# A change to a kernel

A Trainium2 kernel in raw Bass. Each change is traced through the code before it is run; then its result is given, and at the end why.

## The inputs

From the reference program:

~~~python
D_MODEL = 1024
BATCH = 1
SEQ = 256
DEPTH = 1
D_PLE = 256
RWKV_WIDTH = D_MODEL // 2
RWKV_HEAD = 64
RWKV_HEADS = RWKV_WIDTH // RWKV_HEAD
DECAY_LORA = 64
AAA_LORA = 64
GATE_LORA = 128
GN_EPS = RWKV_HEAD * 1e-5
DIFF_WIDTH = D_MODEL // 2
DIFF_HEADS = 4
DIFF_HEAD_DIM = DIFF_WIDTH // DIFF_HEADS // 2
SUBLN_EPS = 1e-5
Q_BLOCK = 128
D_FF = 4 * D_MODEL
NORM_EPS = 1e-6
RWKV_COLS = 3 * RWKV_WIDTH + DECAY_LORA + AAA_LORA + GATE_LORA
ATTN_COLS = 3 * DIFF_WIDTH
GATE_COLS = 2 * D_MODEL
IN_COLS = RWKV_COLS + ATTN_COLS + GATE_COLS
DEPTH_2 = 2
HEAD_DIM = 64
N_HEADS = D_MODEL // HEAD_DIM
D_MIX = N_HEADS * HEAD_DIM
H_A = N_HEADS // 2
H_B = N_HEADS - H_A
H_C = N_HEADS // 2
H_D = N_HEADS - H_C
D_FF_2 = 256 * ((8 * D_MODEL + 3 * 256 - 1) // (3 * 256))
FFN_RES_WEIGHT = 0.5
MOBA_BLOCK = 256
MOBA_TOPK = 3
MOBA_Q_BLOCK = 64
DILATED_BRANCHES = ((128, 1), (512, 4), (2048, 16))
ROPE_THETA = 10000.0
RMS_EPS = 1e-6
N_EVEN = (DEPTH_2 + 1) // 2
def setup_inputs(seed=0):
    out = dict(first_inputs(seed))
    for name, value in second_inputs(seed + 1).items():
        if name != "x":
            out[name + "_2"] = value
    return out
def setup_inputs(seed=0):
    import zlib
    import numpy as np
    out = dict(_drawn_inputs(seed))
    spreads = {}
    factors = {'rwkv_w2': 8.0,
     'rwkv_a0': 3.825,
     'rwkv_a2': 4.428,
     'rwkv_k_k': 7.146,
     'rwkv_k_a': 3.362,
     'rwkv_lnx_w': 3.559,
     'rwkv_lnx_b': 8.0,
     'lam_k1': 2.771,
     'lam_k2': 4.343,
     'norm_ple_g': 8.0,
     'norm_ffn1_2': 4.858,
     'norm_mix_2': 3.583,
     'g_q_b_2': 8.0,
     'g_k_b_2': 8.0,
     'b_f_2': 3.969,
     'g_q_c_2': 8.0,
     'g_k_c_2': 22.07,
     'g_q_d_2': 24.315,
     'g_k_d_2': 23.197,
     'norm_ffn2_2': 5.701}
    for name, (base, spread) in spreads.items():
        noise = np.random.default_rng([zlib.crc32(name.encode()), seed]).standard_normal(out[name].shape)
        drawn = base * np.exp(spread * noise) if base else spread * noise
        out[name] = jnp.asarray(drawn.astype(out[name].dtype))
    for name, factor in factors.items():
        out[name] = (out[name] * factor).astype(out[name].dtype)
    return out
~~~

## The kernel

This version passes the check below. Parts that the changes do not touch are left out, as marked.

~~~python
import math
from contextlib import ExitStack
import numpy as np
import concourse.bass as bass
from concourse import mybir
F = mybir.dt.float32
R = mybir.dt.float32r
ALU = mybir.AluOpType
ACT = mybir.ActivationFunctionType
AX = mybir.AxisListType
S = 256
D = 1024
EPS = 1e-6
BIG = -1.0e30
GAMMA = math.exp(-0.5)
LN_SHIFT = 30.0 * math.log(2.0)
LOWEST = -3.0e38
NRAW = 3
NSPL = 3
PIECE = 2048
FINE = 2
PAIRS = 4
CHUNK = 64
PART_AT = {"Q0": 0, "Q1": 512, "K0": 1024, "K1": 1536, "V0": 2048, "V1": 2560}
PARTS = (("Q1", "Q0", "K0", "K1", "V0", "V1"), ("Q1", "K1", "Q0", "V1", "K0", "V0"))
# ... lines 26 to 31 stand in the diff
    plan = []
    def cols(name, layer, kt, c0, n, w):
        for c in range(c0, c0 + n, w):
            plan.append((name, layer, 0, kt, c, w))
    def deep(name, layer, kt, c0, w=1024):
        per = PIECE // w
        for k in range(0, kt, per):
            plan.append((name, layer, k, per, c0, w))
    def into_x(name, layer, kt, turn=0):
        for k in range(turn, turn + kt - 4, 2):
            plan.append((name, layer, k % kt, 2, 0, 1024))
        for c in (0, 512):
            plan.append((name, layer, (turn + kt - 4) % kt, 4, c, 512))
    for c in RWKV_ORDER:
        cols("w_in", 0, 8, c, 256, 256)
    cols("w_in", 0, 8, 1792, 1024, 256)
    deep("w_in", 0, 8, 2816, 512)
    for c in range(3328, 5376, 512):
        deep("w_in", 0, 8, c, 512)
    cols("w_proj_b", 0, 4, 0, 1024, 512)
    cols("w_proj_a", 0, 4, 0, 1024, 512)
    into_x("w_out", 0, 8)
    cols("w_ff1", 0, 8, 0, 4096, 256)
    into_x("w_ff2", 0, 32)
    deep("w_ple", 0, 2, 0)
    for c in (0, 512):
        deep("w_ple_gate", 0, 8, c, 512)
    def ffn(n, layer):
        for c in range(0, 2816, 256):
            cols(f"ffn{n}_w_gate_2", layer, 8, c, 256, 256)
            cols(f"ffn{n}_w_up_2", layer, 8, c, 256, 256)
        into_x(f"ffn{n}_w_down_2", layer, 22)
    for layer in range(2):
        ffn(1, layer)
        for part in PARTS[layer]:
            name, c = ("w_in_ab_2", "w_in_cd_2")[layer], PART_AT[part]
            if layer == 0 and part in ("Q0", "K0"):
                cols(name, 0, 8, c, 512, 256)
            else:
                deep(name, 0, 8, c, 512)
        into_x("w_out_2", layer, 8, 4 * layer)
        ffn(2, layer)
    return plan
COLS = [("norm_mix_g", 8), ("rwkv_mu", 14), ("rwkv_w0", 4), ("rwkv_a0", 4), ("rwkv_k_k", 4), ("rwkv_k_a", 4),
        ("rwkv_r_k", 4), ("rwkv_lnx_w", 4), ("rwkv_lnx_b", 4), ("diff_subln_g", 1), ("norm_mlp_g", 8),
        ("norm_ple_g", 8), ("norm_ffn1_2", 16), ("norm_mix_2", 16), ("norm_ffn2_2", 16), ("final_norm_g", 8)]
def col_at():
    at, n = {}, 0
    for name, w in COLS:
        at[name] = n
        n += w
    return at, n
CONSTS = [("ident", 128), ("ones128", 128), ("eps", 8), ("over", 64), ("incl", 64), ("dgt", 64), ("dgn", 64), ("ofn", 64),
          ("eye", 64), ("fresh", 256), ("bones", 128),
          ("strict", 128), ("ntri", 128), ("nones", 128), ("caus", 384), ("dil", 384), ("ndist", 384), ("sel", 8),
          ("cos", 128), ("sin", 128)]
def const_at():
    at, n = {}, 0
    for name, w in CONSTS:
        at[name] = (n, w)
        n += w
    return at, n
def constants():
    at, n = const_at()
    c = np.zeros((128, n), np.float32)
    def put(name, a):
        o, w = at[name]
        c[:a.shape[0], o:o + w] = a.reshape(a.shape[0], w)
    p = np.arange(128)
    put("ident", np.eye(128))
    t, n = p[:, None] % 64, np.arange(64)[None, :]
    same = t // 16 == n // 16
    put("strict", p[:, None] < p[None, :])
    put("over", t < n)
    put("incl", t <= n)
    put("dgt", (t < n) & same)
    put("dgn", (t > n) & same)
    put("ofn", (t > n) & ~same)
    put("eye", t == n)
    put("fresh", np.tile(n + 0 * t > 0, (1, 4)))
# ... lines 112 to 135 left out
    at, n = {}, 0
    for name, w in SMALL:
        at[name] = (n, w)
# ... lines 139 to 150 left out
        self.at = {}
# ... lines 152 to 163 left out
def program(nc, ws, xin, pin, colsin, constin, smallin, rowin, out):
# ... lines 165 to 168 left out
    with ExitStack() as ctx:
# ... lines 170 to 404 left out
        due = {"pe": 0.0, "act": 0.0, "dve": 0.0}
# ... lines 406 to 413 left out
        def emit(kind, **fields):
            for eng in [k for k in fields if k in due]:
                cur[0] = max(cur[0], due[eng]) + fields.pop(eng)
                due[eng] = cur[0]
# ... lines 418 to 430 left out
        def split(i):
            while i not in lo_due:
                yield None
        def room(n):
            while len(idle_banks) < n:
# ... lines 436 to 467 left out
        def emit_wanted():
            while hi_next() and not weaving[0]:
                split_hi()
            while lo_next() and not weaving[0]:
                split_lo()
        def hi_track():
            while True:
                while not hi_next():
# ... lines 476 to 478 left out
        def lo_track():
            while True:
                while not lo_next():
# ... lines 482 to 632 left out
        def rows_into_x(name, layer, kts, src, needs, evac, nm, have=None, turn=0):
            def known(kt):
                while not have(kt):
# ... lines 636 to 787 left out
                emit("n_diag", dve=0.6, v=self.rstd, low=h_lo.n)
            def rows(self):
                sl = take()
                emit("n_rows", pe=0.5, dve=0.45, slot=sl, v_diag=self.at_diag)
                give(sl)
                self.done = True
            def h_needs(self, k, b=None):
                return (h_lo.sem, self.v[1 if b is None else b, k // 4])
        class FinalNorm(Norm):
            def __init__(self, gname):
                Norm.__init__(self, gname)
                f = CA["final_norm_g"]
                emit("f_gain", a=self.g, b=cols[:, f:f + 8], v=fin_v.add(), v_a=fin_a.add())
                self.v_row = fin_a.n
                self.g = st[:, 150:158]
            def stat(self, b, h):
                self.squares.append(x_squared.add())
                emit("f_stat", b=b, h=h, x=xt[b, h], v=x_squared.n)
            def gain(self, b, h):
                emit("f_sum", b=b, h=h, sq=self.squares[2 * h + b], row=self.v_row, v=fin_v.add())
            def follow(self, b, h, n, j):
                if (h, n) == (0, 0):
                    emit_hi(j)
                    emit_lo(j)
                elif (b, h) == (0, 0):
                    self.stat(0, 0)
                    self.gain(0, 0)
                elif (b, h, n) == (1, 0, 1):
                    emit_hi(j)
                    emit_lo(j)
                    self.stat(1, 0)
                    self.gain(1, 0)
                elif (b, h, n) == (1, 1, 0):
                    emit_hi(j)
                    self.part(0, 0)
                    self.part(1, 0)
                    emit_lo(j)
                    self.low(0, 0)
                    self.low(1, 0)
                elif (b, h) == (1, 1):
                    self.last_piece = j
            def finish(self):
                def a():
                    self.stat(0, 1)
                    self.stat(1, 1)
                    self.part(0, 1)
                def b():
                    self.part(1, 1)
                    self.low(0, 1)
                    self.low(1, 1)
                    self.gain(0, 1)
                    self.gain(1, 1)
                    self.roots()
                    emit_hi(self.last_piece)
                    self.diag()
                def c():
                    self.rows()
                    emit_lo(self.last_piece)
                return [a, b] + [nothing] * 4 + [c]
            def roots(self):
                self.rstd = rstd_ready.add()
                self.scale = emit("f_roots", sq=self.squares[-1], sums=fin_v.n, y1=fin_p.add(), v=self.rstd)["y1"]
                factors.add()
            def move(self):
                s = emit("f_move", y1=self.scale, x=[fin_v.add() for b in range(2)])
                for b in range(2):
                    xt[b, 0] = xt[b, 1] = (fin_v.sem, s["x"][b])
        def x_add(factor):
            def evac(sl, b, h):
                emit("x_add", dve=0.7, slot=sl, b=b, h=h, factor=factor[b], at=factors.n, x=xt[b, h])
                xt[b, h] = (free[sl.b], sl.n)
            return evac
        def straight(gen):
            cur[0] = 0.0
            for _ in gen:
                cur[0] = 0.0
        def weave(tracks, fill, pool=(), depth=0):
            pool = list(pool)
            live = []
            weaving[0] = True
# ... lines 868 to 875 stand in the diff
            begin(lo_track(), serves=True)
            for g in tracks:
                gen, lead = g if isinstance(g, tuple) else (g, 0.0)
                begin(gen, lead=lead)
            for g in fill:
                begin(g, True)
            dry = 0
            while pool or not all(x["serves"] for x in live):
                while pool and sum(x["pooled"] for x in live) < depth:
                    begin(pool.pop(0), pooled=True)
                ready = [x for x in live if not x["stuck"]]
                if not ready:
                    dry += 1
                    assert dry < 40, "the tracks wait for each other"
                    for x in live:
                        x["stuck"] = False
# ... lines 892 to 901 stand in the diff
                        x["t"] = cur[0]
                    for y in live:
                        if y["stuck"]:
                            y["t"] = max(y["t"], at)
                            y["stuck"] = False
                x["t"] = max(x["t"], besides)
                if x["eng"] == "end":
                    live.remove(x)
                elif x["eng"] is None:
                    x["eng"] = "pe"
                    x["stuck"] = len(script) == n
            weaving[0] = False
            emit_wanted()
        for j in range(NRAW):
            emit("raw", j=j)
        emit("table")
        nm = Norm("norm_mix_g", table=False)
        nm.part(0, 0)
        nm.part(1, 0)
        nm.low(0, 0)
        nm.low(1, 0)
        emit("first_hi")
        nm.part(0, 1)
        nm.part(1, 1)
        emit_hi(0)
        nm.low(0, 1)
        nm.low(1, 1)
        emit("first_lo")
        emit_lo(0)
        emit_hi(1)
        nm.stat(0, 0)
        nm.stat(1, 0)
        emit_lo(1)
        nm.stat(0, 1)
        nm.stat(1, 1)
        nm.root()
        nm.diag()
        emit_hi(2)
        emit_lo(2)
        emit("shift_prep")
        state = {}
        def have(n):
            while c_ready.n < n:
                yield None
        def rwkv_decays():
            yield from have(1)
            yield "act"
            rwkv_a.mark("lora_in")
            emit("lora_in", act=3.4)
            lora = []
            for c2 in range(2):
                yield "pe"
                yield from room(2)
                bw, ba = take(), take()
                emit("lora", pe=1.06, c2=c2, bw=bw, ba=ba)
                lora.append((bw, ba))
            for c2, (bw, ba) in enumerate(lora):
                yield "act"
                emit("lora_out", act=1.45, c2=c2, bw=bw, ba=ba)
                give(bw)
                give(ba)
            yield "dve"
            rwkv_v.mark("mid")
            emit("scan", dve=4.13, lora=[ba for _, ba in lora])
            yield "act"
            rwkv_a.mark("emid")
            emit("mid_exp", act=1.5)
            state["table"], state["ba"] = True, lora[-1][1]
            yield "dve"
            rwkv_v.mark("cc", "cx")
            emit("decay", dve=2.39)
            yield "act"
            rwkv_a.mark("ep", "xp", "in")
            emit("decay_exp", act=2.85)
            state["decays"] = True
        def rwkv_keys():
            yield from have(3)
            yield "act"
            rwkv_k.mark("sq0", "sq1", "kk0")
            emit("kk", act=3.2)
# ... lines 982 to 992 left out
            while "table" not in state:
# ... lines 994 to 1006 left out
            while "decays" not in state:
# ... lines 1008 to 1057 left out
        def rwkv_block(blk):
            while "ab" not in state:
# ... lines 1060 to 1074 left out
            def prods(*jobs, meet=None):
# ... lines 1076 to 1079 left out
                for n, (dst, l, r, plus, over) in enumerate(jobs):
                    if meet and blk == 1:
                        while ("met", meet, n) not in state:
                            yield None
                        sl, at = state["met", meet, n]
                    elif meet:
                        while ("parts", meet, 1) not in state:
# ... lines 1087 to 1134 left out
            while ("al", 1) not in state:
# ... lines 1136 to 1151 left out
            emit("fold", pe=0.6, slots=sls, blk=blk, at=at_[3], at_5=at_[5])
# ... lines 1153 to 1156 left out
            state["fold", blk] = sls[1]
# ... lines 1158 to 1160 left out
        def rwkv_chain():
            old = None
            for blk in range(2):
                while ("mats", blk) not in state:
                    yield None
                at_ = state["mats", blk]
                for q in range(2):
                    w = state["own", blk]
                    if old:
# ... lines 1170 to 1172 left out
                        emit("from_state", pe=0.65, slots=sls, blk=blk, q=q, n=2 * blk + q, old=old,
                             fold=state["fold", blk])
# ... lines 1175 to 1190 left out
        def rwkv_out(blk):
            while ("solved", blk) not in state:
# ... lines 1193 to 1244 left out
        def gates():
            while ("gn_root", 1) not in state or "d_root" not in state or ("gB", 1) not in state:
# ... lines 1247 to 1254 left out
        def diff():
            while "vd" not in state or "bonus" not in state:
# ... lines 1257 to 1275 left out
                exp_v = diff_a.n
                yield "dve"
                emit("d_mix", dve=1.77, exps=exp_v, v=diff_v.add())
                mix_v = diff_v.n
                yield "pe"
                yield from room(1)
                turn = take()
                emit("d_turn", pe=0.34, slot=turn, w=mix_v)
                yield "act"
                emit("d_turned", act=0.5, slot=turn)
                give(turn)
                yield "pe"
                yield from room(1)
                pv = take()
                emit("d_pv", pe=0.8, slot=pv, h=h, turn=turn)
                yield "dve"
                emit("d_pv_out", dve=0.45, act=0.4, slot=pv, v=diff_v.add())
                give(pv)
                yield "pe"
                yield from room(1)
                sl = take()
                emit("d_ss", pe=0.5, slot=sl, pv=pv)
                yield "act"
                emit("d_root", act=0.9, slot=sl, v=diff_a.add())
                if h == 3:
                    state["d_root"] = True
                give(sl)
                rs_v = diff_a.n
                yield "dve"
                emit("d_scale", dve=0.75, rs=rs_v, v=diff_v.add())
                o_v = diff_v.n
                yield "act"
                emit("d_hi", act=0.4, h=h, v=o_v, v_hi=diff_a.add())
                hi_v = diff_a.n
                yield "dve"
                emit("d_lo", dve=0.36, h=h, v_hi=hi_v, v=diff_v.add())
                state["ob_v"] = diff_v.n
            state["ob"] = pv
        to_shift = []
        early = []
        def shifts():
            for n in range(len(RWKV_ORDER)):
                while len(to_shift) <= n:
                    yield None
                p, c, sl, at = to_shift[n]
                yield "dve", at
                emit("shift", dve=0.55, slot=sl, c=c, i=p % 2)
                give(sl)
                yield "act"
                emit("shift_old", act=0.83, slot=sl, c=c, i=p % 2, v=c_part.add())
                yield "dve"
                emit("shift_add", dve=0.7, c=c, i=p % 2, v_part=c_part.n, v=c_ready.add())
        def mixers_fill(nm):
            for p, c in enumerate(RWKV_ORDER):
                def shift(sl, c, nxt, p=p):
                    early.append((p, c, sl, cur[0]))
                    if p == 1:
                        nm.rows()
                    if p:
                        to_shift.extend(early)
                        early.clear()
                    if nxt:
                        emit_lo(nxt)
                    return True
                if p == 0:
                    yield from first_piece(c, nm.h_needs, shift)
                else:
                    yield from cols_piece("w_in", 0, c, "h", nm.h_needs, shift)
            def dq(sl, c, nxt):
                emit("dqk", dve=0.7, slot=sl, n=(c - 1792) // 128)
                if nxt:
                    emit_lo(nxt)
                state["dk"] = sl
            for c in range(1792, 2816, 256):
                yield from cols_piece("w_in", 0, c, "h", nm.h_needs, dq)
            def vd(sl, b, h):
                emit("d_v", act=0.7, slot=sl, b=b, rstd=nm.rstd)
                state["dv"] = sl
            yield from rows_mat("w_in", 0, 8, 2816, 512, "h", nm.h_needs, vd)
            state["vd"] = True
            def gate_in(g, half):
                def evac(sl, b, h):
                    emit("gate_in", dve=0.7, slot=sl, g=g, b=b, half=half, rstd=nm.rstd)
                    state["g" + g, half] = sl
# ... lines 1360 to 1366 stand in the diff
            yield "pe"
            while "ob" not in state or "gates" not in state:
                yield None
            def pb(half):
                def evac(sl, b, h):
                    emit("pb", dve=0.7, slot=sl, b=b, half=half, sig=state["sig", "B", half])
                return evac
            for half in range(2):
                if half:
                    yield "pe"
                    while "oa" not in state:
                        yield None
                yield from rows_mat("w_proj_b", 0, 4, 512 * half, 512, "ob", lambda k, b: (diff_v.sem, state["ob_v"]),
                                    pb(half))
        weave([shifts(), rwkv_decays(), rwkv_keys(), (rwkv_chain(), LEAD), (rwkv_block(0), LEAD), (rwkv_block(1), LEAD),
               (rwkv_out(0), LEAD), (rwkv_out(1), LEAD), (diff(), LEAD + 2.0), gates()],
              [mixers_fill(nm)])
        m_at = {}
        merged = {}
        def pa(half):
            def evac(sl, b, h):
                emit("pa", slot=sl, b=b, half=half, sig=state["sig", "A", half], v=merge_v.add())
                merged[half, b] = merge_v.n
            return evac
        def m_turn(half, b):
            sl = take()
            emit("m_turn", slot=sl, b=b, half=half, v=merged[half, b], v_hi=merge_a.add())
            give(sl)
            m_at[half, b] = (free[sl.b], sl.n)
        def oa_needs(k, b):
            return (rwkv_v.sem, max(rwkv_v.at["oal0"], rwkv_v.at["oal1"]))
        straight(rows_mat("w_proj_a", 0, 4, 0, 512, "oa", oa_needs, pa(0)))
        m_turn(0, 0)
        spread(rows_mat("w_proj_a", 0, 4, 512, 512, "oa", oa_needs, pa(1)), [lambda: m_turn(0, 1)], 4)
        m_turn(1, 0)
        for b in range(2):
            for h in range(2):
                xt[b, h] = (x_in[b][h], 32)
        nm = Norm("norm_mlp_g", table=False)
        def last_turn():
            m_turn(1, 1)
            emit("x_again", last=m_at[1, 1])
        spread(rows_into_x("w_out", 0, 8, "m", lambda k, b: m_at[k // 4, b], x_add((1.0, 1.0)), nm), [last_turn], 4)
        emit("tail_in", x=xt[0, 0])
        f_at = {}
        r_at = {}
        def relu_half(sl, c, u):
            r_at[c, u] = second_half("relu", sl, c, u, f_at.get(c // 128 - 4))
        def relu(sl, c, nxt, other):
            n = c // 128
            emit("relu", slot=sl, other=other, n=n, halves=(r_at[c, 0], r_at[c, 1]), v_r=ff_v.add(), v_hi=ff_a.add(), v=ff_v.add())
            f_at[n] = f_at[n + 1] = ff_v.n
            if nxt:
                emit_lo(nxt)
        spread(wide_two([("w_ff1", 0, 0, relu_half, relu), ("w_ff1", 0, 256, relu_half, relu)], nm.h_needs), nm.finish())
        for c in range(512, 4096, 256):
            straight(wide_runs("w_ff1", 0, c, nm.h_needs, relu_half, relu))
        emit("p_split", v_hi=ple_a.add(), v=ple_v.add())
        p_v = ple_v.n
        plo_at = {}
        def ple(sl, b, h):
            emit("ple", slot=sl, b=b, h=h)
            plo_at[b, h] = sl
        nm = Norm("norm_ple_g", table=False)
        straight(rows_into_x("w_ff2", 0, 32, "s", lambda k, b: (ff_v.sem, f_at[k]), x_add(by_square), nm))
        spread(rows_mat("w_ple", 0, 2, 0, 1024, "p", lambda k, b: (ple_v.sem, p_v), ple), nm.finish(False))
        def ple_gate(sl, b, h):
            emit("ple_gate", slot=sl, b=b, h=h, rstd=gate_nm.rstd, plo=plo_at[b, h], x=xt[b, h], v=ple_v.add())
            xt[b, h] = (ple_v.sem, ple_v.n)
        gate_nm = nm
        nm = FinalNorm("norm_ffn1_2")
        straight(rows_by_half("w_ple_gate", 0, "h", gate_nm.h_needs, ple_gate, nm))
        def swiglu(n, layer, nm, nxt_nm):
            at_ = {}
            sig = {}
            halves = {}
            def gate_half(sl, c, u):
                halves["gate", c, u] = second_half("gate", sl, c, u, at_.get(c // 128 - 4))
            def up_half(sl, c, u):
                halves["up", c, u] = second_half("up", sl, c, u, at_.get(c // 128 - 4))
# ... lines 1447 to 1468 left out
        def attention(layer, nm, nxt_nm):
# ... lines 1470 to 1474 left out
            def finish():
                yield "pe", due["pe"] + 1.2
                nm.part(1, 1)
                nm.stat(1, 1)
                squared = due["act"]
# ... lines 1480 to 1512 left out
            def norms(j, count):
                for n in range(j, count, 2):
                    while len(todo) <= n or nm.rstd is None:
# ... lines 1516 to 1531 left out
            def forget():
# ... lines 1533 to 1538 left out
                while not nm.done:
# ... lines 1540 to 1572 left out
            def projections():
                for part in PARTS[layer]:
                    if part[0] == "V":
                        yield from rows_mat(wn, 0, 8, PART_AT[part], 512, "h", nm.h_needs, vv(int(part[1])))
                    elif layer == 0 and part[1] == "0":
                        while not nm.done:
# ... lines 1579 to 1586 left out
            def sticks(m):
# ... lines 1588 to 1600 left out
                while state.get(("sticks", e)) == "busy":
                    yield None
                before, state["sticks", e] = state.get(("sticks", e)), "busy"
# ... lines 1604 to 1650 left out
            def heads(m):
                n = (m + 4 * layer) % 8
                while n >= PAIRS and n - PAIRS not in over:
                    yield None
                while m not in q_at or m not in k_at or (layer == 1 and m < 4 and "forget" not in state):
# ... lines 1656 to 1658 left out
                while m // 4 not in v_at:
# ... lines 1660 to 1686 left out
        def tensor_program(e):
# ... lines 1688 to 1704 left out
            for s in script:
# ... lines 1706 to 1931 left out
                elif kind == "from_state":
# ... lines 1933 to 1935 left out
                    read_out(s["fold"])
# ... lines 1937 to 1949 left out
                elif kind == "fold":
# ... lines 1951 to 2130 left out
        def scalar_program(e):
# ... lines 2132 to 2143 left out
            for s in script:
# ... lines 2145 to 2318 left out
                elif kind == "gate_sig":
                    part = {"A": gA, "B": gB}[s["g"]][:, :, 512 * s["half"]:512 * s["half"] + 512]
# ... lines 2321 to 2332 left out
                    e.copy(half_to[s["to"]][s["j"]][:, s["u"], :], b2(sl)[:, 1, :]).then_inc(half_a.sem, 1)
# ... lines 2334 to 2430 left out
        def vector_program(e):
# ... lines 2432 to 2466 left out
            for s in script:
# ... lines 2468 to 2520 left out
                    e.wait_ge(factors.sem, s["at"])
# ... lines 2522 to 2749 left out
                elif kind == "gate_in":
# ... lines 2751 to 2753 left out
                    e.tensor_scalar({"A": gA, "B": gB}[s["g"]][:, b, o], banks[sl.b][:, :], rstd[b], None,
# ... lines 2755 to 3086 left out
~~~

## The check

Each version is built for the chip and then run in the instruction-level simulator with its race detector on. The run must end, and the outputs must be finite and agree with the reference within bounds. A version can fail by a data race, a semaphore race, a deadlock, NaN or inf, wrong values, a read of memory that it has not written, or a refusal by the build. The simulator fills memory that was never written with NaN and refuses most reads of bytes that still belong to an earlier tile.

## Change 1, to the kernel above

~~~diff
--- before.py
+++ after.py
@@ -26,6 +26,8 @@
 HANDOVER = 0.2
 LEAD = 10.0
 ROOT = 3.0
+ALONE = 1.4
+SWITCH = 0.1
 RWKV_ORDER = (1536, 512, 768, 0, 256, 1024, 1280)
 LN_EXP = "natural_log_exp_and_others"
 def stream_plan():
@@ -868,8 +870,15 @@
             def begin(gen, filler=False, pooled=False, serves=False, lead=0.0):
                 live.append({"gen": gen, "eng": "pe", "t": due["pe"], "fill": filler, "pooled": pooled, "serves": serves,
                              "lead": lead, "stuck": False})
+            streamed = [False]
             def when(x):
-                return max(due[x["eng"]], x["t"]) + (0.01 if x["fill"] else 0.0)
+                at = max(due[x["eng"]], x["t"])
+                if x["fill"]:
+                    return at + (0.01 if streamed[0] else SWITCH)
+                if x["eng"] == "pe" and streamed[0]:
+                    there = sum(y["eng"] == "pe" and not y["fill"] and not y["stuck"] and y["t"] <= due["pe"] for y in live)
+                    return at if there > 1 else max(due["pe"], x["t"] + ALONE)
+                return at
             def turn(x):
                 return (when(x), x["t"] - x["lead"])
             begin(hi_track(), serves=True)
@@ -892,10 +901,13 @@
                     continue
                 x = min(ready, key=turn)
                 n = len(script)
-                at = when(x)
+                at = max(due[x["eng"]], x["t"])
+                busy = due["pe"]
                 cur[0] = 0.0 if x["fill"] else x["t"]
                 told = next(x["gen"], "end")
                 x["eng"], besides = told if isinstance(told, tuple) else (told, 0.0)
+                if due["pe"] > busy:
+                    streamed[0] = x["fill"]
                 if len(script) > n:
                     dry = 0
                     if not x["fill"]:
@@ -1360,7 +1372,7 @@
                 return evac
             for g, c in (("A", 3328), ("B", 4352)):
                 yield "pe"
-                while g == "B" and ("fold", 1) not in state:
+                while g == "B" and (("fold", 0) not in state or ("fold", 1) not in state):
                     yield None
                 for half in range(2):
                     yield from rows_mat("w_in", 0, 8, c + 512 * half, 512, "h", nm.h_needs, gate_in(g, half))
~~~

### Trace

1. The diff, hunk by hunk.
- Hunk 1 adds the build-time constants `ALONE = 1.4` and `SWITCH = 0.1`. It touches no buffer.
- Hunk 2 adds the flag `streamed` and rewrites `when(x)`, the key by which `weave` picks the next track. It alters the order of entries in `script`, and so the order on the TensorE, ScalarE and VectorE queues and the bank that `take()` hands out.
- Hunk 3 takes `at` from `max(due[x["eng"]], x["t"])` instead of `when(x)`, records `busy = due["pe"]`, and sets `streamed[0] = x["fill"]` when a step advanced TensorE time.
- Hunk 4 makes the `gB` projections (`w_in` columns 4352 and 4864) wait at build time for `("fold", 0)` as well as `("fold", 1)`.
No engine instruction, operand, shape or allocation is added or removed.

2. Do the new names resolve at build time? `streamed = [False]` stands before `when` and before the first `begin`. `due` has the keys "pe", "act" and "dve". `when` reads `due[x["eng"]]`, so `x["eng"]` must never be `None` or "end" there. The lines `if x["eng"] == "end": live.remove(x)` and `elif x["eng"] is None: x["eng"] = "pe"` run before the next `min(ready, key=turn)`. The new sum over `live` only compares `y["eng"]` with "pe" and indexes no table with it. `busy` is a local of `weave`; the string "busy" in `sticks` is a value, not a name. No Python error arises from these lines.

3. `when` run by hand, with `due["pe"] = 20.0`.
- First trips: `streamed[0]` is False, the filler's key is `at + 0.1`, a track's key is `at`. The filler's `t` is not advanced by `if not x["fill"]`, so while on "pe" its key follows `due["pe"]`.
- After a filler step that emits TensorE work, `streamed[0]` is True and the filler's key is 20.01. A lone track on "pe" with `t = 19.5` gets `max(20.0, 20.9) = 20.9` and loses to the filler. With `t = 18.0` it gets `max(20.0, 19.4) = 20.0` and wins.
- Two unstuck tracks on "pe" with `t <= 20.0` give `there = 2`, and each keeps `at`.
- After a track's TensorE step, `streamed[0]` is False. The filler's key is 20.1, and any track with `at` under 20.1 goes first.
The effect is that track matmuls are grouped and delayed by at most 1.4 units of modelled time.

4. Can a track starve, or `assert dry < 40` fire? Every filler step with TensorE work raises `due["pe"]`, so the filler's key passes `x["t"] + 1.4` after a few steps. A filler step that emits nothing and yields `None` sets `x["stuck"] = len(script) == n` to True and leaves `ready`, so the delayed track becomes the minimum. `dry` grows only when every live track is stuck, and `dry = 0` follows any emit. The server tracks `hi_track` and `lo_track` begin with `"eng": "pe"` and fall back to "pe" after a `None`, so they too can be delayed by 1.4 and can count in `there`. The consumer of a piece waits in `split(i)` with `while i not in lo_due: yield None`, becomes stuck, and the server then runs. Delay alone does not close a cycle.

5. Hunk 3. The new `at` is used only in `y["t"] = max(y["t"], at)` for stuck tracks. It drops the 0.01, 0.1 or 1.4 addend, which is a modelled time and reaches no instruction. `cur[0]` is set as before.

6. Hunk 4: can the added condition block for ever? `state["fold", blk] = sls[1]` is set in `rwkv_block(blk)` after `emit("fold", ...)`. Block 0 needs `"ab"`, the meeting points `("parts", meet, 1)` and `("al", 1)`; all come from tracks, fed by the `RWKV_ORDER` pieces that the filler has already passed before the `gA`/`gB` loop. Nothing printed in `rwkv_block` waits for `("gB", ·)`; the printed reader of that key is `gates()`. The filler at this wait has finished both `rows_mat` calls for "A", whose bank handling is left out. The condition is a strict tightening: `gate_in` for "B" is emitted after both folds.

7. Why does that matter for `gB`? The guard suggests that `gB` reuses bytes that the folds still need, though the allocation lines are left out. `emit("fold", pe=0.6, ...)` puts both folds on the TensorE queue, and the `gB` projection matmuls follow them there. The Trainium skill, "PSUM — Partial Sum Buffer", states that matmuls start and complete in program order. The VectorE write `e.tensor_scalar({"A": gA, "B": gB}[s["g"]][:, b, o], banks[sl.b][:, :], rstd[b], ...)` reads the projection's bank; its wait lines (2751 to 2753) are left out. Under the new order block 0, which waits on block 1 at the `meet` points, can fold later than block 1, and the added condition covers exactly that order.

8. Do the other tracks rely on timing rather than on guards? The printed cross-track links include:
- `rwkv_decays` and `rwkv_keys` wait on `have(1)` and `have(3)`, then on "table" and "decays".
- `rwkv_chain` waits on `("mats", blk)` and passes `fold=state["fold", blk]`, which TensorE meets with `read_out(s["fold"])`.
- `diff` waits on "vd" and "bonus"; "vd" is set after `state["dk"]` and `state["dv"]`.
- `gates` waits on `("gn_root", 1)`, "d_root" and `("gB", 1)`.
- `pb` waits on "ob" and "gates", and the second half on "oa".
Inside `diff`, values such as `mix_v = diff_v.n` and `rs_v = diff_a.n` are captured directly after the `add()`, with no yield between, so another order does not shift them. `gates` names only `("gn_root", 1)`; no printed line orders block 0's root before it.

9. Counters with marks: `rwkv_a.mark`, `rwkv_v.mark` and `rwkv_k.mark` are each called directly before an `emit` on one engine, so the values follow that engine's script order. The same PSUM page states that the ScalarE and VectorE queues are strict FIFO. It also warns that an increment on a trailing nop is no completion signal; the diff moves no increment.

10. PSUM banks. `yield from room(1)` or `room(2)` stands directly before most printed `take()` calls in tracks, and `give(sl)` follows the reader's emit. A new order changes which bank is taken, and the slot carries `free[sl.b]` and `sl.n` with it. A bank shortage could stall the build: `early` holds filler banks until `shifts` gives them back, and `shifts` needs no bank itself. The `take` and `give` bodies are left out.

11. `streamed` is rebuilt per `weave` call, so the attention weaves (`norms`, `projections`, `heads`, `sticks`) are reordered too. Their printed guards include `q_at`, `k_at`, `v_at`, `over`, `nm.done`, `nm.rstd`, "forget" and the "busy" lock. The calls and most bodies are left out.

12. Weighing. The printed lines show no certain fault. Possible ones, in order: a data race on a reused buffer whose order came from the old timing in a left-out section, then a stall among tracks caught by the `dry` assertion. The riskiest access is the `gate_in` write into `gB` after a late fold of block 0, and `while g == "B" and (("fold", 0) not in state or ("fold", 1) not in state)` closes it. The version is expected to pass.

Verdict before the run: it passes the check (chance of passing: 66 in 100).

### Result

The version read memory that it had not written, or went out of bounds.

~~~text
RuntimeError: Attempt to read data for sbuf tensor a40_106 (id: 63) accessed memory that's potentially conflicting with
  - a1_67 (line 230, 
~~~

## Trying a fix

The message, cut after "(line 230,", says that a read of a40_106 (id 63) met bytes still held by a1_67; which buffers these are is not printed. Likely a gate or mixer tile shares bytes with an earlier RWKV tile. The new `when` holds back a lone track on "pe" by up to `ALONE`, also after each `yield None`, which sets "pe". The filler gains that time at every step. Only "B" waits for the folds; "A" starts `rows_mat` straight after "vd", so `gate_in` can fill `gA` while the blocks still use the older tile, and `gate_sig` reads it later. A repair has to order both gate inputs after both folds. The same slip may stand in `gates`, which names only `("gn_root", 1)`.

~~~diff
--- before.py
+++ after.py
@@ -1256,5 +1256,5 @@
                 state["oa"] = True
         def gates():
-            while ("gn_root", 1) not in state or "d_root" not in state or ("gB", 1) not in state:
+            while any(("gn_root", blk) not in state for blk in range(2)) or "d_root" not in state or ("gB", 1) not in state:
                 yield None
             for g in "BA":
@@ -1373,5 +1373,5 @@
             for g, c in (("A", 3328), ("B", 4352)):
                 yield "pe"
-                while g == "B" and (("fold", 0) not in state or ("fold", 1) not in state):
+                while ("fold", 0) not in state or ("fold", 1) not in state:
                     yield None
                 for half in range(2):
~~~

With the guard on both gates, no `gate_in` entry precedes either fold, and `gates` follows both roots. Neither the blocks nor `diff` is seen to wait for a gate input, so the stall should end. The risks are that `("gn_root", 0)` is never set, that the pause changes bank order, and above all that the two named tiles belong to another track or to an attention weave, since their names are not printed. Chance of passing: 36 in 100.

The patched version failed with a data race.

~~~text
RaceCondition: Single-core race (core 0)
WRITE(a40_106) without proper synchronization with prior op WRITE(a40_106) which is Activation instruction #175, but this WRITE is only synchronized with Activation instructions through #173.
Prior Instruction I-991 : ACT Activation wait:S[bank_free6]>=19 out=[dt.float32@a40_106_set+512:[[2048, 128], [1024, 2], [1, 512]]] in=[dt.float32@a40_106_set+512:[[2048, 128], [1024, 2], [1, 512]], 0, 1, 0] func=ActivationFunctionType.Sigmoid  update:S[gate_act]++1
[cut]
~~~

### A second try, on top of the first

The first cause was wrong: the fault is still there and only shows differently. The new message, cut at its end, makes a40_106 a gate tile: I-991, Activation #175, applies Sigmoid in place to both 1024-wide rows from offset 512, that is to both values of `b` in half 1, after only bank_free6>=19. A later write of the tile waits for Activation through #173 only. `gate_in` stores `state["g" + g, half] = sl` at every evacuation, so `("gB", 1)` exists after one `b`. The new order in `when` likely lets `gates` run then: `gate_sig` takes that slot, reads the other `b` unwritten, and `gate_in` writes it later. The repair needs a key set after `rows_mat` returns, as "vd" is. The wait of "A" for the folds goes back.

~~~diff
--- before.py
+++ after.py
@@ -1256,5 +1256,5 @@
                 state["oa"] = True
         def gates():
-            while any(("gn_root", blk) not in state for blk in range(2)) or "d_root" not in state or ("gB", 1) not in state:
+            while any(("gn_root", blk) not in state for blk in range(2)) or "d_root" not in state or ("gated", "B") not in state:
                 yield None
             for g in "BA":
@@ -1373,8 +1373,9 @@
             for g, c in (("A", 3328), ("B", 4352)):
                 yield "pe"
-                while ("fold", 0) not in state or ("fold", 1) not in state:
+                while g == "B" and (("fold", 0) not in state or ("fold", 1) not in state):
                     yield None
                 for half in range(2):
                     yield from rows_mat("w_in", 0, 8, c + 512 * half, 512, "h", nm.h_needs, gate_in(g, half))
+                state["gated", g] = True
             yield "pe"
             while "ob" not in state or "gates" not in state:
~~~

`("gated", "B")` appears only after both halves and both values of `b` have been evacuated, so the slot that `gate_sig` takes is the last one, and the in-order VectorE queue puts the other `b` before it. The filler sets the key before it waits for "gates", so no cycle arises. What remains is that the new order in `when` exposes another unguarded link in a left-out section or an attention weave, which this early failure would have hidden. Chance of passing: 80 in 100.

The patched version passed the check.

The pass confirms that `gates` has to follow the whole of `gB`; the patched version was not run on a chip. The new key cures the fault and keeps the change whole. That `rows_mat` returns only after its last evacuation rests on its left-out body. The wait for `("gn_root", 0)`, left from the first try, guesses at left-out lines, and no run tested it alone. The first try's "The filler gains that time at every step" is false: with `there > 1` a track keeps `at`.

## Why change 1 failed

The rule comes from the code: a `state` key that releases a reader has to mean that the writer of every byte it touches is already emitted, and the reader's wait has to cover the last of those writes. `gate_in` writes only `[:, b, o]`, while `gate_sig` takes `[:, :, 512 * s["half"]:512 * s["half"] + 512]`. The kernel before the change has the same early key; likely only its old order protected it, with both evacuations emitted before `gates()` ran (not run). A chip could be harmed too: the Trainium skill, "Trainium Architecture — The Big Picture", states that engines synchronize only through semaphores, so an unordered read could get stale bytes.

The trace in hindsight. Step 8 went wrong. It lists "`gates` waits on `("gn_root", 1)`, "d_root" and `("gB", 1)`" and takes the last key on trust. It never opened the line that sets the key, although the printed `evac(sl, b, h)` and the printed `gate_sig` slice were enough to compare.

Step 6 called hunk 4 "a strict tightening" and tested it only for a stall. It missed that a later `gB` can make `("gB", 1)` the last condition of `gates()`. Step 7 therefore weighed only the write into `gB`, and step 12 called that write after a late fold the riskiest access; neither looked at the first read. The first try followed the same track, and its extra wait for the folds left the fault in place.

The numbers of step 3 recount correctly (20.9, 20.0, 20.1). Its bound of "at most 1.4 units" is too tight: the filler can begin a step just before `x["t"] + ALONE`, and the track then waits for the whole of that step. The stall named in step 12 did not occur: the build finished, and the patched version keeps those scheduling lines.

To carry over. When a change reorders or delays tracks in a build-time scheduler, open the line that sets each guard key and compare it with the reader's slice. A key set at every call of a per-block callback opens at the first block, while the reader may span all blocks.
